# A change to a kernel

A Trainium2 kernel in raw Bass. Each change is traced through the code before it is run; then its result is given, and at the end why.

## The inputs

From the reference program:

~~~python
D_MODEL = 1024
BATCH = 1
SEQ = 256
DEPTH = 1
ATT_Q_HEADS = 8
ATT_KV_HEADS = 2
ATT_HEAD_DIM = 64
WINDOW = 128
ATT_BLOCK = 128
GLA_HEADS = 4
GLA_DK = 64
GLA_DV = 128
GLA_GATE_RANK = 16
GLA_GATE_NORMALIZER = 16.0
GLA_CHUNK = 64
N_EXPERTS = 32
TOP_K = 4
D_EXPERT = 1024
SWIGLU_LIMIT = 7.0
SWIGLU_ALPHA = 1.702
MOE_BLOCK = 128
NORM_EPS = 1e-6
ATT_WIDTH = ATT_Q_HEADS * ATT_HEAD_DIM
ATT_KV_WIDTH = ATT_KV_HEADS * ATT_HEAD_DIM
GLA_K_WIDTH = GLA_HEADS * GLA_DK
GLA_V_WIDTH = GLA_HEADS * GLA_DV
MIX_WIDTH = ATT_WIDTH + GLA_V_WIDTH
IN_SPLITS = (ATT_WIDTH, ATT_KV_WIDTH, ATT_KV_WIDTH, GLA_K_WIDTH, GLA_K_WIDTH, GLA_V_WIDTH, GLA_V_WIDTH, GLA_GATE_RANK)
IN_WIDTH = 2 * ATT_WIDTH + 2 * ATT_KV_WIDTH + 2 * GLA_K_WIDTH + 2 * GLA_V_WIDTH + GLA_GATE_RANK - ATT_WIDTH
D_FF = 2816
A_HEADS = 8
A_HEAD_DIM = 64
A_WIDTH = A_HEADS * A_HEAD_DIM
MOBA_BLOCK = 256
MOBA_TOPK = 3
Q_CHUNK = 64
G_GROUPS = 8
G_CHUNK = 128
G_WIDTH = 512
G_GROUP_DIM = G_WIDTH // G_GROUPS
def setup_inputs(seed=0):
    out = dict(first_inputs(seed))
    for name, value in second_inputs(seed + 1).items():
        if name != "x":
            out[name + "_2"] = value
    return out
def setup_inputs(seed=0):
    import zlib
    import numpy as np
    out = dict(_drawn_inputs(seed))
    spreads = {}
    factors = {'g_post_mix': 4.626,
     'g_post_ffn': 8.0,
     'g_gla_norm': 2.715,
     'sinks': 4.359,
     'b_router': 3.606,
     'b_mlp1': 7.807,
     'b_mlp2': 8.0,
     'ffn1_norm_2': 2.792,
     'mix_norm_2': 2.812,
     'gmlp_ln_g_2': 8.0,
     'gmlp_ln_b_2': 45.82,
     'gmlp_b_s_2': 3.798,
     'b_gate_2': 8.0,
     'ffn2_norm_2': 3.149}
    for name, (base, spread) in spreads.items():
        noise = np.random.default_rng([zlib.crc32(name.encode()), seed]).standard_normal(out[name].shape)
        drawn = base * np.exp(spread * noise) if base else spread * noise
        out[name] = __import__('jax').numpy.asarray(drawn.astype(out[name].dtype))
    for name, factor in factors.items():
        out[name] = (out[name] * factor).astype(out[name].dtype)
    return out
~~~

## The kernel

This version passes the check below. Parts that the changes do not touch are left out, as marked.

~~~python
from contextlib import ExitStack
import numpy as np
import concourse.bass as bass
from concourse import mybir
F32 = mybir.dt.float32
F32R = mybir.dt.float32r
BF16 = mybir.dt.bfloat16
I32 = mybir.dt.int32
U32 = mybir.dt.uint32
A = mybir.AluOpType
F = mybir.ActivationFunctionType
AX = mybir.AxisListType.X
# ... lines 13 to 34 left out
class Lane:
# ... lines 36 to 40 left out
    def __call__(self, fn, *after, sig=True):
        self.ops.append((flat(after) + ([(self.sem, self.n)] if self.serial and self.n else []), fn, sig))
# ... lines 43 to 50 left out
        for after, fn, sig in self.ops:
# ... lines 52 to 63 left out
        self.i, self.ap, self.src, self.arrived, self.before, self.free = i, ap, src, arrived, before, None
# ... lines 65 to 74 left out
    def add(self, src, *before):
        i = self.slots[self.pos]
        self.pos = (self.pos + 1) % len(self.slots)
        self.uses[i] += 1
        k = int(np.prod(src.shape[1:]))
        ap = self.ring[0:src.shape[0], i * SLOT:i * SLOT + k]
        if len(src.shape) == 3:
            ap = ap.rearrange("p (a b) -> p a b", a=src.shape[1])
        s = Slot(i, ap, src, (self.sems[i], 16 * self.uses[i]), (self.last[i], flat(before) + self.held[i]))
        self.held[i] = []
        self.last[i] = s
        self.items.append(s)
        return s
# ... lines 88 to 94 left out
        self.free = []
    def __getitem__(self, k):
        return self.t[k]
    def take(self):
        f, self.free = self.free, []
        return f
def first(nc, ctx, I, env):
    V, S, G, T = env.V, env.S, env.G, env.T
    at, banks, stream, sem = env.at, env.banks, env.stream, env.sem
    SC = env.scratch
    pk = at(env.p, [PK_N], F32)
    ident = at(env.q + 512, [128], F32)
# ... lines 107 to 119 left out
    env.ident, env.iota, env.identb, env.mask = ident, iota, identb, mask
# ... lines 121 to 126 left out
    xs = at(SC, [2, 1024], F32)
# ... lines 128 to 158 left out
    d_pk = stream.side(pk, I["pk"], sem("d_pk"))
    d_x = stream.side(x1, I["x"], sem("d_x"))
# ... lines 161 to 165 left out
    for j in (2, 0, 1, (1, 0, 2), 3, (1, 2, 4), 4, (1, 4, 6), 5, (1, 6, 8), 6, (2, 0, 3), 7, (2, 3, 6), 8, (2, 6, 8)):
        if isinstance(j, int):
            win[j] = stream.add(I["w_in"][j])
            if j == 0:
                d_wup = stream.side(wup, I["w_up"], sem("d_wup"))
# ... lines 171 to 177 left out
    d_b1 = [stream.side(bh[i], I["b_mlp1"][:, 1024 * i:1024 * i + 1024], sem(f"d_b1{i}"), lambda: t_b1_room)
# ... lines 179 to 238 left out
        bk.free = [b]
# ... lines 240 to 261 left out
        sqx.append(S(lambda e, t=t: e.activation(xs[:, t, :], x1[:, t, :], F.Square, accum_out=st[:, 24 + t:25 + t]),
                     d_x.arrived))
# ... lines 264 to 290 left out
        bk.free = [a]
        return a
    def mod_cols(q, bk, a):
        w = bk.take()
        for i in range(4):
            b = T(lambda e, i=i: e.transpose(bk[:, 128 * i:128 * i + 128], Mrow[:, 128 * i:128 * i + 128], ident),
                  a, w, sig=(i == 3))
# ... lines 298 to 301 left out
        bk.free = [c]
# ... lines 303 to 344 left out
    def cols(j, c0, out, bk, w):
# ... lines 346 to 348 left out
        if j in t_w:
            h = wh[SPLIT.index(j) % 2]
            for kt in range(8):
                for x, y in ((h, hh), (h, hl), (wl[j], hh)):
                    a = T(lambda e, kt=kt, x=x, y=y, n=n: e.matmul(out, x[:, kt, cc], y[:, kt, :], start=(n == 0),
                                                                   stop=(n == 23)), t_w[j][c0 // 128], t_hp[kt], w,
                          sig=(n == 23))
# ... lines 356 to 361 left out
    def toks(j, c0, n, t, out, w):
        s = win[j]
        tt = slice(128 * t, 128 * t + 128)
        if j in t_w:
            h = wh[SPLIT.index(j) % 2]
            i = 0
            for kt in range(8):
                for x, y in ((h, hh), (h, hl), (wl[j], hh)):
                    a = T(lambda e, kt=kt, x=x, y=y, i=i: e.matmul(out, y[:, kt, tt], x[:, kt, :], start=(i == 0),
                                                                   stop=(i == 23)), t_w[j], t_hp[kt], w,
                          sig=(i == 23))
# ... lines 373 to 406 left out
        bk.free = [a]
# ... lines 408 to 415 left out
    def qk(c):
        bks = pair[c % 2]
        for bk in bks:
            w = bk.take()
            T(lambda e, bk=bk: e.matmul(bk[:, 0:384], identb, mask, start=True, stop=False, skip_group_check=True),
              t_mask, t_idb, w, sig=False)
        for hh, bk in enumerate(bks):
            r = slice(64 * hh, 64 * hh + 64)
            T(lambda e, bk=bk, r=r: e.matmul(bk[:, 0:128], qT[r, c, 0:128], kT[r, 0:128], start=False, stop=True,
                                             skip_group_check=True), t_q[c], t_kT, sig=False)
# ... lines 426 to 462 left out
    def turn(c):
        tr = []
        for hh, bk in enumerate(pair[c % 2]):
            w = bk.take()
            for i in range(3):
                a = T(lambda e, bk=bk, hh=hh, i=i: e.transpose(
                    bk[:, 128 * i:128 * i + 128], Pb[c % 2][:, hh, 128 * i:128 * i + 128], ident), t_sm[c], w,
                    sig=(i == 2))
# ... lines 471 to 475 left out
        b0.free, b1.free = [e0], [e1]
        t_PT[c] = [e0, e1]
    def values(c):
        bk = pair[c % 2][0]
        w = bk.take()
        for t in range(2):
            for hh in range(2):
                r = slice(64 * hh, 64 * hh + 64)
                for kb in range(t + 1):
                    a = T(lambda e, t=t, hh=hh, r=r, kb=kb: e.matmul(
                        bk[r, 128 * t:128 * t + 128], av[:, kb, r],
                        PT[:, hh, 128 * (t + kb):128 * (t + kb) + 128], start=(kb == 0), stop=(kb == t),
                        skip_group_check=True, tile_position=(0, 64 * hh)), t_PT[c], t_av, w)
        t_pv[c] = a
        t_att[c] = V(lambda e: e.tensor_copy(mixT[:, c, :], bk[:, 0:256]), a)
        bk.free = [t_att[c]]
# ... lines 492 to 500 left out
    for kt in range(8):
        j = kt % 4
        a = T(lambda e, kt=kt, j=j: e.matmul(banks[6][32 * j:32 * j + 32, 0:256], wga[:, kt, :], h1T[:, kt, :],
                                             start=(kt < 4), stop=(kt >= 4), skip_group_check=True,
                                             tile_position=(0, 32 * j)), t_h[kt], w, sig=(kt == 7))
    t_ga = S(lambda e: e.activation(gaT, banks[6][:, 0:256], F.Identity, bias=ident[:, 16:17]), a, t_id)
# ... lines 507 to 512 left out
    for t in range(2):
        a = T(lambda e, t=t: e.matmul(banks[6][:, 256 * t:256 * t + 256], gaT[:, 128 * t:128 * t + 128],
                                      wup, start=True, stop=True), t_ga, d_wup.arrived, w6)
# ... lines 516 to 524 left out
    t_gq = S(lambda e: e.activation(gq, banks[7][:, :].rearrange("p (c n) -> p c n", c=2), F.Copy, scale=0.125), b)
# ... lines 526 to 536 left out
    values(0)
# ... lines 538 to 549 left out
    t_gk = S(lambda e: e.activation(gk, banks[4][:, :].rearrange("p (c n) -> p c n", c=2), F.Copy), b)
# ... lines 551 to 553 left out
    t_km = G(lambda e: e.tensor_tensor(E1n, gk, E1n, A.mult), t_gk, e1n)
    t_qm = G(lambda e: e.tensor_tensor(E1, gq, E1, A.mult), t_gq, e1)
    dec = at(env.q + 1584 + 128, [8], F32)
    t_dec = V(lambda e: e.tensor_copy(dec, v4(E0)[:, :, 63]), e0)
    t_qe = [G(lambda e, x=x: e.tensor_tensor(qe[64 * x:64 * x + 64, x], gq[64 * x:64 * x + 64],
# ... lines 559 to 568 left out
    values(1)
# ... lines 570 to 578 left out
    for t in range(2):
        for hp in range(2):
            a = T(lambda e, t=t, hp=hp: e.transpose(banks[6][:, 128 * (2 * t + hp):128 * (2 * t + hp) + 128],
                                                    E2[:, hp, 128 * t:128 * t + 128], ident), t_kl, w6)
    t_klt = S(lambda e: e.activation(klt, banks[6][:, :].rearrange("p (t h c) -> p t h c", t=2, h=2), F.Copy), a)
# ... lines 584 to 592 left out
    t_gv = [S(lambda e: e.activation(gv[:, 0, :], banks[7][:, :], F.Copy), b),
            V(lambda e: e.tensor_copy(gv[:, 1, :], banks[4][:, :]), b)]
    banks[7].free, banks[4].free = [t_gv[0]], [t_gv[1]]
    values(2)
    t_gt1b = []
    def gt1_half(i):
        a = row_half(i, banks[6], diag, t_dg)
        a = S(lambda e: e.activation(gt1b[:, 512 * i:512 * i + 512], banks[6][:, :], F.Copy), a)
# ... lines 601 to 606 left out
    pt = lambda n: (n // 2, slice(64 * (n % 2), 64 * (n % 2) + 64))
    ab = [banks[0], banks[1]]
    w = [b.take() for b in ab]
    for hp in range(2):
        for n in range(4):
            for x in range(2):
                r = slice(64 * x, 64 * x + 64)
                a = T(lambda e, hp=hp, n=n, x=x, r=r: e.matmul(
                    ab[x][pt(n)[1], 64 * (2 * hp + n // 2):64 * (2 * hp + n // 2) + 64],
                    E1n[r, hp, 64 * n:64 * n + 64], E1[r, hp, 64 * n:64 * n + 64], start=True, stop=True,
                    skip_group_check=True), t_qm, t_km, w)
    t_AT = []
    for x in range(2):
        for p in range(2):
            r = slice(64 * p, 64 * p + 64)
# ... lines 622 to 630 left out
    def silu_up(j, bk, b):
        c = slice(512 * j, 512 * j + 512)
        a = S(lambda e: e.activation(gf[:, c], bk[:, :], F.Copy), b)
        bk.free = [a]
        ex = S(lambda e: e.activation(rso[:, c], gf[:, c], F.Exp, scale=-1.0), a, t_pv[3])
        return ex
    def silu_down(j, ex):
        c = slice(512 * j, 512 * j + 512)
# ... lines 639 to 644 left out
    values(3)
# ... lines 646 to 654 left out
    for hp in range(2):
        for n in range(3):
            for x in range(2):
                r = slice(64 * x, 64 * x + 64)
                t, rt = pt(n)
                h = 2 * hp + x
                a = T(lambda e, hp=hp, n=n, r=r, t=t, rt=rt, h=h: e.matmul(
                    kv(hp, n)[r], klt[rt, t, hp, r], gv[rt, t, 128 * h:128 * h + 128],
                    start=True, stop=True, skip_group_check=True), t_klt, t_gv, w)
# ... lines 664 to 674 left out
    for h in range(4):
        for t in range(2):
            o = banks[2 + h // 2][:, 256 * (h % 2) + 128 * t:256 * (h % 2) + 128 * t + 128]
            a = T(lambda e, h=h, t=t, o=o: e.matmul(o, gv[:, t, 128 * h:128 * h + 128],
                                                    AT[:, h % 2, 2 * (h // 2) + t, :], start=True, stop=False,
                                                    skip_group_check=True), t_AT, w, t_gv)
            for n in (2 * t, 2 * t + 1):
                if n:
                    a = T(lambda e, h=h, n=n, o=o: e.matmul(
                        o[:, 64 * (n % 2):64 * (n % 2) + 64], St[:, h // 2, n - 1, :],
                        qe[:, h % 2, h // 2, 64 * n:64 * n + 64], start=False, stop=True,
                        skip_group_check=True), t_qe, b)
# ... lines 687 to 689 left out
    def bias_part(i):
        c = slice(1024 * i, 1024 * i + 1024)
        h = bh[i]
        a = S(lambda e: e.activation(env.b1[0:32, c], h, F.Copy), d_b1[i].arrived)
        a = G(lambda e: e.tensor_tensor(h, h, env.b1[0:32, c], A.subtract), a)
        b = S(lambda e: e.activation(bm, h, F.Copy), a, t_PT[3], t_pv[3], env.t_b1[-1:])
        a = G(lambda e: e.tensor_tensor(h, h, bm, A.subtract), b)
        b = S(lambda e: e.activation(env.b1[32:64, c], bm, F.Copy), b)
        a = S(lambda e: e.activation(env.b1[64:96, c], h, F.Copy), a)
# ... lines 699 to 702 left out
    def project(kt, t, *after):
        s = wout[kt // 2]
        for i in range(2):
            a = T(lambda e, i=i: e.matmul(
                yb[2 * t + i][:, :], mixT[:, kt, 128 * t:128 * t + 128],
                s.ap[:, kt % 2, 512 * i:512 * i + 512], start=(kt == 0), stop=(kt == 7)), s.arrived, *after)
        s.free = a
# ... lines 710 to 713 left out
    def normed(i):
        o = banks[2 + i][:, :]
        c = slice(512 * i, 512 * i + 512)
# ... lines 717 to 720 left out
        bk.free = [b]
# ... lines 722 to 740 left out
    def residual(t, done, meanwhile=None):
        half = lambda i: slice(512 * i, 512 * i + 512)
# ... lines 743 to 769 left out
    def transposed(t, i):
        bk = tb[t][i]
        w = bk.take()
        for k in range(4):
            kt = 4 * i + k
            a = T(lambda e, k=k, kt=kt: e.transpose(bk[:, 128 * k:128 * k + 128],
                                                    x1[:, t, 128 * kt:128 * kt + 128], ident), t_x1[t][i], w)
        o, v = x1T[:, 4 * i:4 * i + 4, 128 * t:128 * t + 128], bk[:, :].rearrange("p (k n) -> p k n", k=4)
        if i:
            c = S(lambda e: e.activation(o, v, F.Copy), a, t_oo)
        else:
            c = V(lambda e: e.tensor_copy(o, v), a, t_oo)
        bk.free = [c]
        t_xT[t].append(c)
    def parts(t):
        x, rs = x1[:, t, :], ss[:, 14 + t:15 + t]
        a = S(lambda e: e.activation(xb[:, 0, t], x, F.Copy, scale=rs), t_rs[t], w_end)
        t_xb[0].append(a)
        if t:
            b = S(lambda e: e.activation(tmp[:, t, :], x, F.Copy, scale=rs), t_rs[t])
# ... lines 790 to 793 left out
    def second_part(t, a):
        t_xb[1].append(S(lambda e: e.activation(xb[:, 1, t], tmp[:, t, :], F.Copy), a))
# ... lines 796 to 811 left out
    def clear(t):
        for d in range(2):
            bk = banks[2 + 2 * t + d]
            w = bk.take()
            env.t_acc.append(T(lambda e, bk=bk: e.matmul(
                bk[:, :], zb[0:32, :], identb[0:32].unsqueeze(1).to_broadcast([32, 4, 128]),
                start=True, stop=True, skip_group_check=True), t_zb, t_idb, w))
    def route(t):
        bk = lgr[t]
        w = bk.take()
        for kt in range(8):
            j = kt % 4
            a = T(lambda e, kt=kt, j=j: e.matmul(bk[32 * j:32 * j + 32, 0:128], wrg[:, kt, :],
                                                 x1T[:, kt, 128 * t:128 * t + 128], start=(kt < 4), stop=(kt >= 4),
                                                 skip_group_check=True, tile_position=(0, 32 * j)),
# ... lines 827 to 833 left out
        bk.free = [t_lg[t]]
# ... lines 835 to 853 left out
        s_.free = t_y
    residual(1, t_y, lambda: best(0))
    clear(1)
# ... lines 857 to 861 left out
    clear(0)
# ... lines 863 to 880 left out
        bk.free = [env.t_cnt]
# ... lines 882 to 899 left out
    for i in (10, 11, 12, 0):
        stream.held[i] = flat([w_end])
    stream.held[RING - 3] = flat([t_oo])
    stream.held[RING - 2] = flat([t_oo, m2])
    stream.held[RING - 1] = flat(t_x1)
# ... lines 905 to 907 left out
def moe(nc, ctx, I, env):
    V, S, G, T = env.V, env.S, env.G, env.T
    at, banks, stream, sem = env.at, env.banks, env.stream, env.sem
    SC = env.scratch
    ident, iota, pos, Gt, xb, st = env.ident, env.iota, env.pos, env.Gt, env.xb, env.st
# ... lines 913 to 915 left out
    SGT = at(SC + 6656, [2, 256], F32)
    g, sg, l = [at(SC + 7296 + 512 * i, [512], F32) for i in range(3)]
    aT = at(SC + 8832, [4, 128], F32)
# ... lines 919 to 922 left out
    SGx = at(X + 160, [2, 128], F32)
    posx = at(X + 416, [2], F32)
    SGTx = at(X + 640, [256], F32)
    xTx = at(X + 896, [8, 32], F32)
    gx, sx, lx = [at(X + 1152 + 256 * i, [256], F32) for i in range(3)]
    aTx = at(X + 1920, [2, 128], F32)
    yx = at(X + 2176, [256], F32)
    b1, sel = env.b1, env.sel
    b2 = at(SC + 14080, [512], F32)
    gT = at(SC + 14592, [128], F32)
    acc = [[banks[2], banks[3]], [banks[4], banks[5]]]
    UG, UL, Y, M = banks[0], banks[1], banks[6], banks[7]
    gt2b = at(SC + 13056, [1024], F32)
    diag = at(SC + 14080, [8, 128], F32)
    env.gt2b = gt2b
    w1, w2 = {}, {}
# ... lines 939 to 946 stand in the diff
    t_iox = G(lambda e: e.iota(iotx, [[0, 4], [1, 32]], base=1, channel_multiplier=0,
                               allow_small_or_imprecise_dtypes=True), env.t_x1, env.t_xb)
    def start(e):
        w = M.take()
        for j in range(4):
            a = T(lambda e, j=j: e.matmul(M[32 * j:32 * j + 32, 0:128], Gt[:, j // 2, :], ident, start=True,
                                          stop=True, skip_group_check=True, tile_position=(0, 32 * j)), env.t_G, w)
        t_gT = V(lambda e: e.tensor_copy(gT, M[:, 0:128]), a, env.t_y)
        M.free = [t_gT]
        for j in range(4):
            r = slice(32 * j, 32 * j + 32)
            a = T(lambda e, j=j, r=r: e.matmul(acc[j // 2][j % 2][:, :], gT[r, :], b2[r, :], start=False, stop=True,
                                               skip_group_check=True, tile_position=(32 * j, 0)),
                  t_gT, [d.arrived for d in d_b2], scat[e // 2 - 2])
            t_acc.append(a)
    t_acc = env.t_acc
    gathered, sg_read, t_S, t_SG, t_xT, t_SGT, t_ysb, scat = {}, {}, {}, {}, {}, {}, {}, {}
# ... lines 964 to 980 left out
    def gather(e):
        w = M.take()
        todo = [(kt, t, p) for kt in range(8) for p in range(3) for t in range(2)]
        if e == 0:
            todo.sort(key=lambda k: (k[2], k[1]))
        for n, (kt, t, p) in enumerate(todo):
            a = T(lambda q, kt=kt, t=t, p=p, n=n: q.matmul(
                M[:, 64 * kt:64 * kt + 64], xb[:, p, t, 128 * kt:128 * kt + 128], Sb[e % 2][:, t, :],
                start=(n == 0), stop=(n == 47), skip_group_check=True), env.t_xb[p][t], t_S[e],
                w, sig=(n == 47))
        gathered[e] = a
        gm = env.gm2.unsqueeze(2).to_broadcast([128, 8, 64])
        sh = env.sh2.unsqueeze(2).to_broadcast([128, 8, 64])
        m = M[:, :].rearrange("p (k s) -> p k s", k=8)
        t_xT[e] = []
        for h in ((slice(0, 4), slice(4, 8)) if e == 0 else (slice(0, 8),)):
            x = xT[e % 2][:, h]
            b = V(lambda q, h=h, x=x: q.tensor_tensor(x, m[:, h], gm[:, h], A.mult), a, up.get(e - 2), env.t_gm2)
# ... lines 999 to 1013 stand in the diff
            for d in range(2):
                a = T(lambda q, t=t, d=d: q.matmul(acc[t][d][:, :], SGT[:, d, 128 * t:128 * t + 128], ysb[:, d, :],
                                                   start=False, stop=True, skip_group_check=True),
                      t_ysb[p], t_SGT[p], t_acc)
                done.append(a)
        scat[p] = a
        env.t_acc_done = [done[0:2], done[2:4]]
    up, aT_free = {}, []
    def gemm1(e):
        w = UG.take() + UL.take()
        for U, o in ((UG, 0), (UL, 1)):
            for j in range(2):
                T(lambda q, U=U, o=o, j=j: q.matmul(
                    U[64 * j:64 * j + 64, :], sel[:, e:e + 1].to_broadcast([96, 64]),
                    b1[:, 1024 * j + o:1024 * j + 1024:2], start=True, stop=False, skip_group_check=True,
                    tile_position=(0, 64 * j)), env.t_b1, env.t_sel, w, sig=False)
        for kt in range(8):
            s = w1[e][kt]
            for U, o in ((UG, 0), (UL, 1)):
                for j in range(2):
                    a = T(lambda q, U=U, o=o, j=j, s=s, kt=kt: q.matmul(
                        U[64 * j:64 * j + 64, :], xT[e % 2][:, kt, :], s.ap[:, 1024 * j + o:1024 * j + 1024:2],
                        start=False, stop=(kt == 7), skip_group_check=True, tile_position=(0, 64 * j)),
                        s.arrived, t_xT[e][kt], sig=(o == 1 and j == 1))
            s.free = a
        up[e] = a
        b = V(lambda q: q.tensor_scalar(g, UG[:, :], LIMIT, None, A.min), a)
        UG.free = [b]
# ... lines 1042 to 1067 stand in the diff
        b = V(lambda q: q.tensor_copy(ysb[rows[1], 1, :], Y[rows[1], :]), a, b)
        t_ysb.setdefault(e // 2, []).append(b)
        Y.free = [b]
    xs, ys = sem("xs"), sem("ys")
    cnt = env.cnt
    regs = {}
    def steps(e, first):
        out = []
        ps = lambda t: posx[:, t:t + 1]
        if first:
            out.append(("G", lambda q: q.tensor_scalar(posx, pos[:, :, e], -64.0, None, A.add)))
        else:
            out.append(("G", lambda q: q.tensor_scalar(posx, posx, -32.0, None, A.add)))
        for t in range(2):
            out.append(("G", lambda q, t=t: q.tensor_scalar(Sx[:, t, :], iotx[:, 0:32], ps(t), None, A.is_equal)))
        for t in range(2):
            out.append(("G", lambda q, t=t: q.tensor_scalar(SGx[:, t, :], iotx, ps(t), Gt[:, t, e:e + 1],
                                                            A.is_equal, A.mult)))
        def pe_gather(q):
            for kt in range(8):
                n = 0
                for t in range(2):
                    for p in range(3):
                        q.matmul(M[:, 32 * kt:32 * kt + 32], xb[:, p, t, 128 * kt:128 * kt + 128], Sx[:, t, :],
                                 start=(n == 0), stop=(n == 5), skip_group_check=True)
                        n += 1
            for t in range(2):
                a = q.transpose(M[:, 256 + 128 * t:256 + 128 * t + 128], SGx[:, t, :], ident)
# ... lines 1096 to 1099 left out
        m = M[:, 0:256].rearrange("p (k s) -> p k s", k=8)
        out.append(("V", lambda q: q.tensor_tensor(xTx, m, gm, A.mult)))
        out.append(("V", lambda q: q.tensor_tensor(xTx, xTx, sh, A.add)))
        out.append(("V", lambda q: q.tensor_copy(SGTx, M[:, 256:512])))
        def pe_up(q):
            for j in range(4):
                q.matmul(Y[32 * j:32 * j + 32, :], sel[:, e:e + 1].to_broadcast([96, 32]),
                         b1[:, 512 * j:512 * j + 512], start=True, stop=False, skip_group_check=True,
                         tile_position=(0, 32 * j))
            for kt in range(8):
                q.wait_ge(*w1[e][kt].arrived)
                for j in range(4):
                    a = q.matmul(Y[32 * j:32 * j + 32, :], xTx[:, kt, :], w1[e][kt].ap[:, 512 * j:512 * j + 512],
                                 start=False, stop=(kt == 7), skip_group_check=True, tile_position=(0, 32 * j))
            return a
        out.append(("T", pe_up))
        out.append(("V", lambda q: q.tensor_scalar(gx, Y[:, 0:512:2], LIMIT, None, A.min)))
        out.append(("S", lambda q: q.activation(sx, gx, F.Sigmoid, scale=ALPHA)))
        out.append(("V", lambda q: q.tensor_scalar(lx, Y[:, 1:512:2], LIMIT, -LIMIT, A.min, A.max)))
        out.append(("V", lambda q: q.scalar_tensor_tensor(lx, lx, 1.0, gx, A.add, A.mult)))
        out.append(("V", lambda q: q.tensor_tensor(lx, lx, sx, A.mult)))
        n_up = len(out)
        def pe_turn(q):
            for c in range(2):
                a = q.transpose(Y[:, 128 * c:128 * c + 128], lx[:, 128 * c:128 * c + 128], ident)
            return a
        out.append(("T", pe_turn))
        out.append(("S", lambda q: q.activation(aTx, Y[:, 0:256].rearrange("p (c n) -> p c n", c=2), F.Copy)))
        def pe_down(q):
            for f in range(8):
                j, c = divmod(f, 2)
                q.wait_ge(*w2[e][j].arrived)
                for d in range(4):
                    a = q.matmul(UL[32 * d:32 * d + 32, 0:256], aTx[:, c, 32 * j:32 * j + 32],
                                 w2[e][j].ap[:, c, 256 * d:256 * d + 256], start=(f == 0), stop=(f == 7),
                                 skip_group_check=True, tile_position=(0, 32 * d))
            return a
        out.append(("T", pe_down))
        out.append(("S", lambda q: q.activation(yx, UL[:, 0:256], F.Copy)))
        for h in range(2):
            def pe_scatter(q, h=h):
                for t in range(2):
                    for d in (h, h + 2):
                        a = q.matmul(acc[t][d // 2][:, 256 * (d % 2):256 * (d % 2) + 256],
                                     SGTx[32 * d:32 * d + 32, 128 * t:128 * t + 128], yx[32 * d:32 * d + 32, :],
                                     start=False, stop=True, skip_group_check=True, tile_position=(32 * d, 0))
                return a
            out.append(("T", pe_scatter))
        return out, n_up
# ... lines 1149 to 1169 left out
    def extras(e, todo, k0, k1, past0, before):
        n = len(todo)
        whole = k0 == 0 and k1 == n
        def run(name):
            first_waits = flat([env.t_cnt, before, t_acc, env.t_b1])
            def f(q):
                c, past = regs[name]
                q.reg_load(c, cnt[0:1, e:e + 1])
                q.reg_mov(past, past0)
                with q.While(lambda: q.snap(c) > q.snap(past)):
                    if name == "T":
                        for sm, val in first_waits:
                            q.wait_ge(sm, val)
                    for k in range(k0, k1):
                        who, fn = todo[k]
                        if who == name:
                            q.wait_ge(xs, 4 + k)
                            fn(q).then_inc(xs, 1)
                    if k1 == n:
                        turn_over(name, q, n)
                    if whole:
                        q.reg_add(past, past, 32)
                    else:
                        q.reg_mov(past, 256)
            return f
        for name, lane in (("G", G), ("V", V), ("S", S), ("T", T)):
            lane.raw(run(name), env.t_cnt)
    choose(0)
    gather(0)
    env.the_gates()
    for e in range(NE):
        t0 = G(lambda q, e=e: q.tensor_scalar(posx, pos[:, :, e], -64.0, None, A.add), env.t_pos, t_iox)
        share(e)
        if e + 1 < NE:
            choose(e + 1)
        before = [UG.free, UL.free, Y.free, M.free, list(scat.values())[-1:]]
        turn, _ = steps(e, False)
        first_turn, n_up = steps(e, True)
        extras(e, turn, 0, len(turn), 96, before + [t0])
        extras(e, first_turn, 0, n_up, 64, before + [t0])
        ta = gemm1(e)
        if e == SPARE:
            start(e)
        if e % 2:
            gates(e // 2)
        elif e:
            scatter(e // 2 - 1)
        if e + 1 < NE:
            gather(e + 1)
        if e == SPARE + 2:
            a = env.row_diag(env.modT[:, 40:48], env.pkc("g_post_ffn"), diag, t_acc)
            a = [env.row_half(i, (UG, UL)[i], diag, a) for i in range(2)]
# ... lines 1222 to 1228 stand in the diff
    env.t_moe = scat[n]
    env.t_moe_all = [scat[n], t_ysb[n], t_xT[NE - 1], t_SGT[n], ta, t_SG[n]]
    k = stream.slots[stream.pos - 1]
    u = up[NE - 1]
    env.t_units = [u, [u, gathered[NE - 1]], u] + [env.t_moe_all] * 3
    env.t_ysb_last = t_ysb[n]
    env.last_slot = k
    env.acc = [acc[0][0], acc[0][1], acc[1][0], acc[1][1]]
UNITS = 6
PAIRS = [("g", 0), ("kq", 0), ("kq", 1), ("g", 1), ("kq", 2), ("g", 2), ("kq", 3)] + [("g", s) for s in range(3, 8)]
def second(nc, ctx, I, out, env):
    V, S, G, T = env.V, env.S, env.G, env.T
    at, banks, stream, sem = env.at, env.banks, env.stream, env.sem
    at_r = env.at_r
    SC = env.scratch
    LOW, MID, HI, GB = 0, 13 * SLOT, SC + 12288, 11 * SLOT
    ident, x1, st, mask, identb = env.ident, env.x1, env.st, env.mask, env.identb
# ... lines 1246 to 1286 left out
    stream.use(env.slots2)
    d_pk2 = stream.side(pk2[:, 0:40], I["pk2"], sem("d_pk2"))
    half = {}
    def load(src, keys):
        s = stream.add(src)
        s.free = []
        for k, key in enumerate(keys):
            half[key] = (s, s.ap.rearrange("p a b -> p (a b)")[:, 1024 * k:1024 * k + 1024])
    def ffn_stream(n):
        for s in range(11):
            for w in ("gate", "up", "down"):
                load(I[f"ffn{n}_w_{w}"][s], [(n, w, 2 * s), (n, w, 2 * s + 1)])
    ffn_stream(1)
    d_ws = stream.side(wsT, I["w_s"], sem("d_ws"), gone)
    d_ln = stream.side(lnb.rearrange("p a b -> p (a b)"), I["ln"].partition_broadcast(128), sem("d_ln"),
                       lambda: env.t_x2)
    bs = sem("d_bs")
    for x in range(2):
        d_bs = stream.side(bsb[64 * x:64 * x + 64], I["b_s"][x].partition_broadcast(64), bs, lambda: env.t_x2)
    for s in range(2):
        load(I["w_zu"][s], [("zu", 2 * s), ("zu", 2 * s + 1)])
    for s in range(4):
        load(I["w_v"][s], [("v", 2 * s), ("v", 2 * s + 1)])
    for w, s in PAIRS:
        if w == "kq":
            load(I["w_kq"][s], [("k", s), ("q", s)])
        else:
            load(I["w_g"][s], [("g", s, 0), ("g", s, 1)])
    for s in range(4):
        load(I["w_b"][s], [("b", 2 * s), ("b", 2 * s + 1)])
    for s in range(4):
        load(I["w_out2"][s], [("wo", 2 * s), ("wo", 2 * s + 1)])
    ffn_stream(2)
    d_fn = stream.side(fnb, I["final"].partition_broadcast(128), sem("d_fn"), lambda: env.t_mixed)
# ... lines 1321 to 1323 left out
    def split(key):
# ... lines 1325 to 1328 left out
        h = S(lambda e: e.activation(Wh[i], src, F.Copy), s.arrived, w)
        l = (G if key in ((1, "up", 0), (1, "gate", 1)) else V)(
            lambda e: e.tensor_tensor(Wl[i], src, f32(Wh[i]), A.subtract), h, s.arrived, w)
# ... lines 1332 to 1335 left out
        def __init__(self, keys, products, after=None):
# ... lines 1337 to 1357 left out
    def cols(key, o, w, h, l, tn, nk=8, part=0):
# ... lines 1359 to 1362 left out
        for k in range(nk):
            for a, b in ((wh, h), (wh, l), (wl, h)):
                r = T(lambda e, a=a, b=b, k=k, n=n: e.matmul(o, a[:, part * nk + k, :], b[:, k, :], start=(n == 0),
                                                             stop=(n == 3 * nk - 1)), th, tl, w,
                      tn[k] if len(tn) == nk else tn, sig=(n == 3 * nk - 1))
                n += 1
        return r
    def rows(key, bks, w, h, l, k, first, last, order=((0, 0), (0, 1), (1, 0), (1, 1))):
        i, th, tl = split_done[key]
        res = {}
        for t, c in order:
            tt = slice(128 * t, 128 * t + 128)
            cc = slice(512 * c, 512 * c + 512)
            for n, (a, b) in enumerate(((h, Wh[i]), (l, Wh[i]), (h, Wl[i]))):
                res[t, c] = T(lambda e, a=a, b=b, n=n, t=t, c=c, tt=tt, cc=cc: e.matmul(
                    bks[2 * t + c][:, :], a[:, k, tt], b[:, cc], start=(first and n == 0),
                    stop=(last and n == 2), skip_group_check=True), th, tl, w, sig=(n == 2))
# ... lines 1380 to 1405 left out
    def turned(gain, bks, xw):
        t_n.clear()
        for b in range(4):
            bk = bks[b]
            w = bk.take()
            for k in range(4):
                kt, t = 2 * b + k // 2, k % 2
                a = T(lambda e, bk=bk, k=k, t=t, kt=kt: e.transpose(
                    bk[:, 128 * k:128 * k + 128], x1[:, t, 128 * kt:128 * kt + 128], ident), xw[t][kt // 4], w)
            hs = [S(lambda e, k=k, b=b, bk=bk: e.activation(nh[:, 2 * b + k, :], bk[:, 256 * k:256 * k + 256], F.Copy,
                                                            scale=pkc(gain, 2 * b + k)), a, d_pk2.arrived,
# ... lines 1417 to 1426 left out
        t_dg = [V(lambda e, t=t: e.tensor_scalar(dg[t], ident, RS(t, 5), None, A.mult), a[t], env.t_rsb)
                for t in range(2)]
        def spread(bk=bks[3]):
# ... lines 1430 to 1433 left out
            env.t_rsb = [S(lambda e: e.activation(rsb, bk[:, 0:256], F.Copy), a, env.rsb_read)]
# ... lines 1435 to 1439 left out
    def ffn(n, order):
        ta, dn = {}, {}
        dw = []
        def gu(f):
# ... lines 1444 to 1449 left out
            def after(tok):
                p = f % 2
                z = gu_[p]
                a = V(lambda e: e.tensor_tensor(z, two(bk[:, :]), rs2, A.mult), tok, env.t_rsb, ta.get(f - 2))
                bk.free = [a]
                env.rsb_read = [a]
                b = S(lambda e: e.activation(sgm[:, p, :], z[:, 0, :], F.Sigmoid), a, ta.get(f - 2))
# ... lines 1457 to 1459 left out
                h = S(lambda e: e.activation(ah[:, i, :], act[:, p, :], F.Copy), a, dn.get(f - NA))
                ta[f] = V(lambda e: e.tensor_tensor(al[:, i, :], act[:, p, :], f32(ah[:, i, :]), A.subtract),
# ... lines 1462 to 1465 left out
        def down(f):
            def products():
                if f == 0:
                    dw.extend(t for b in d_bank for t in b.take())
                dn[f] = rows((n, "down", f), d_bank, [dw, ta[f]], ah, al, f % NA, f == 0, f == 21,
# ... lines 1471 to 1516 left out
    M = {}
    def mix_start():
        M["ws"] = G(lambda e: e.affine_select(out=wsT, in_=wsT, pattern=[[0, 8], [1, 128]], compare_op=A.is_ge,
                                              fill=0.0, base=0, channel_multiplier=-1), d_ws.arrived)
        M["mask"] = G(lambda e: e.memset(mask[:, 128:256], 0.0))
# ... lines 1522 to 1532 left out
    def qk(c):
        b2 = sets[c % 2]
        w = [b.take() for b in b2]
        for hh in range(2):
            T(lambda e, bk=b2[hh]: e.matmul(bk[:, 0:384], identb, mask, start=True, stop=False,
                                            skip_group_check=True), M["mask"], w, sig=False)
        for t in range(2):
            for hh in range(2):
                r = slice(64 * hh, 64 * hh + 64)
                a = T(lambda e, bk=b2[hh], r=r, t=t: e.matmul(
                    bk[:, 128 * t:128 + 256 * t], kq[r, c, 1, 128 * t:128 * t + 128], kq[r, c, 0, 0:128 + 128 * t],
                    start=False, stop=True, skip_group_check=True), tkq[c])
# ... lines 1545 to 1549 left out
        k4 = slice(4 * c, 4 * c + 4)
# ... lines 1551 to 1559 left out
        M["x", c] = x
    def shares(c):
        k4 = slice(4 * c, 4 * c + 4)
        b = V(lambda e: e.reciprocal(ssum[:, k4], ssum[:, k4]), M["x", c])
# ... lines 1564 to 1569 left out
    def turn(c):
        tr = []
        tb = sets[c % 2]
        for hh in range(2):
            w = tb[hh].take()
            for i in range(3):
                a = T(lambda e, hh=hh, i=i: e.transpose(tb[hh][:, 128 * i:128 * i + 128],
                                                        Pb[c % 2][:, hh, 128 * i:128 * i + 128], ident),
# ... lines 1578 to 1581 left out
        e1 = S(lambda e: e.activation(PT[:, 1, :], tb[1][:, 0:384], F.Copy), tr[1], pvd.get(c - 1))
        tb[0].free, tb[1].free = [e0], [e1]
        t_PT[c] = [e0, e1]
    def values(c):
        ob = sets[c % 2][0]
        w = ob.take()
        for t in range(2):
            for hh in range(2):
                r = slice(64 * hh, 64 * hh + 64)
                for kb in range(t + 1):
                    a = T(lambda e, t=t, hh=hh, r=r, kb=kb: e.matmul(
                        ob[r, 128 * t:128 * t + 128], vt[:, kb, 128 * c + 64 * hh:128 * c + 64 * hh + 64],
                        PT[:, hh, 128 * (t + kb):128 * (t + kb) + 128], start=(kb == 0), stop=(kb == t),
                        skip_group_check=True, tile_position=(0, 64 * hh)), t_PT[c], t_v, w)
        pvd[c] = a
        h = S(lambda e: e.activation(oh[:, c, :], ob[:, 0:256], F.Copy), a, env.t_down)
        l = V(lambda e: e.tensor_tensor(ol[:, c, :], ob[:, 0:256], f32(oh[:, c, :]), A.subtract), h)
        ob.free = [l]
        t_o.append(l)
    t_v, t_zv, t_o = [], [], []
    vb = [banks[4], banks[6], banks[5], banks[7]]
    def vjob(k):
# ... lines 1604 to 1606 left out
        def after(tok):
            if k == 7:
                for t in range(2):
# ... lines 1610 to 1612 left out
                    t_zv.append(S(lambda e, t=t, rs=rs: e.activation(vn[:, t, :], vb[2 * t + 1][:, :], F.Copy,
# ... lines 1614 to 1627 left out
    def zu_out(i):
        bk = zub[i]
        a = V(lambda e: e.tensor_tensor(zuT[:, 2 * i:2 * i + 2, :], two(bk[:, :]), rs2, A.mult), M["zup", i],
              env.t_rsb)
        bk.free = [a]
        M["zu", i] = a
    def zujob(c, out=True):
        bk = zub[c // 2]
        def products():
            w = bk.take() if c % 2 == 0 else []
            M["zup", c // 2] = cols(("zu", c), bk[:, 256 * (c % 2):256 * (c % 2) + 256], w, nh, nl, t_n)
            return M["zup", c // 2]
# ... lines 1640 to 1645 left out
    def later(fn):
        if M.get("sigmoids"):
            for f in waiting:
                f()
            waiting.clear()
# ... lines 1651 to 1665 left out
    def sigmoid(c):
        for x in range(2):
            t_sig[c] = S(lambda e, x=x: e.activation(sgt[c][:, x, :], sgt[c][:, x, :], F.Sigmoid,
                                                     bias=pkc("b_gate", 8 * x + c)), t_lg[c], d_pk2.arrived)
    def sigmoids():
        S.raw(lambda e: e.preload_act_table_set("sigmoid_and_others"))
        M["sigmoids"] = True
        later(None)
    def bjob(c):
# ... lines 1675 to 1679 left out
        def after(tok):
# ... lines 1681 to 1684 left out
            a = V(lambda e: e.tensor_tensor(m, pm[:, 0:256], pm[:, 256:512], A.add), a, t_m.get(c - 2), M["nx"])
# ... lines 1686 to 1716 left out
    def spatial(i):
        mb = bbk[i]
        w = mb.take()
        for y in range(2):
            for t in range(2):
                for x in range(2):
                    g = 4 * i + 2 * y + x
                    a = T(lambda e, y=y, t=t, x=x, g=g: e.matmul(
                        mb[64 * x:64 * x + 64, 256 * y + 128 * t:256 * y + 128 * t + 128],
                        vn[:, t, 64 * g:64 * g + 64], wsT[:, g, :], start=True, stop=True,
                        skip_group_check=True, tile_position=(0, 64 * x)), M["nx"][t], M["ws"], w)
# ... lines 1728 to 1732 left out
        mb.free = [b]
# ... lines 1734 to 1801 left out
def build(nc, I, out):
    with ExitStack() as ctx:
# ... lines 1804 to 1829 left out
        env.V, env.S, env.G, env.T = [Lane(sem(f"n_{n}"), n == "pool") for n in ("dve", "act", "pool", "pe")]
        env.stream = Stream(arena, [sem(f"w_{i}") for i in range(RING)], RING)
# ... lines 1832 to 1842 left out
        def _(sp):
            for s in env.stream.items:
# ... lines 1845 to 1849 left out
                sp.dma_start(s.ap, s.src).then_inc(s.arrived[0], 16)
# ... lines 1851 to 1933 left out
~~~

## The check

Each version is built for the chip and then run in the instruction-level simulator with its race detector on. The run must end, and the outputs must be finite and agree with the reference within bounds. A version can fail by a data race, a semaphore race, a deadlock, NaN or inf, wrong values, a read of memory that it has not written, or a refusal by the build. The simulator fills memory that was never written with NaN and refuses most reads of bytes that still belong to an earlier tile.

## Change 1, to the kernel above

~~~diff
--- before.py
+++ after.py
@@ -939,8 +939,8 @@
     stream.use(list(range(5, 13)) + [0, 13, 14, 1, 2, 3, 4, 15])
     for e in range(NE):
         w1[e] = [stream.add(I["w_mlp1"][e, 128 * k:128 * k + 128, :]) for k in range(8)]
-        w2[e] = [stream.add(I["w_mlp2"][e, 256 * k:256 * k + 256, :].rearrange("(a p) n -> p a n", p=128))
-                 for k in range(4)]
+        w2[e] = {k: stream.add(I["w_mlp2"][e, 256 * k:256 * k + 256, :].rearrange("(a p) n -> p a n", p=128))
+                 for k in (0, 2, 1, 3)}
         if e == SPARE - 1:
             d_b2 = [stream.side(b2[32 * j:32 * j + 32], I["b_mlp2"][:, 512 * (j % 2):512 * (j % 2) + 512],
                                 sem(f"d_b2{j}"), env.t_y) for j in range(4)]
@@ -999,15 +999,15 @@
             t_xT[e] += [V(lambda q, h=h, x=x: q.tensor_tensor(x, x, sh[:, h], A.add), b)] * (h.stop - h.start)
         M.free = [b]
     def gates(p):
-        w = UL.take()
+        w = Y.take()
         for x in range(2):
             for t in range(2):
-                a = T(lambda q, t=t, x=x: q.transpose(UL[:, 256 * x + 128 * t:256 * x + 128 * t + 128],
+                a = T(lambda q, t=t, x=x: q.transpose(Y[:, 256 * x + 128 * t:256 * x + 128 * t + 128],
                                                       SG[:, t, 64 * x:64 * x + 128], ident), t_SG[p], w)
         sg_read[p] = a
-        t_SGT[p] = S(lambda q: q.activation(SGT, UL[:, :].rearrange("p (x n) -> p x n", x=2), F.Copy), a,
+        t_SGT[p] = S(lambda q: q.activation(SGT, Y[:, :].rearrange("p (x n) -> p x n", x=2), F.Copy), a,
                      scat.get(p - 1))
-        UL.free = [t_SGT[p]]
+        Y.free = [t_SGT[p]]
     def scatter(p):
         done = []
         for t in range(2):
@@ -1042,26 +1042,35 @@
         c = S(lambda q: q.activation(sg, g, F.Sigmoid, scale=ALPHA), b)
         d = V(lambda q: q.tensor_scalar(l, UL[:, :], LIMIT, -LIMIT, A.min, A.max), a, aT_free)
         UL.free = [d]
-        d = V(lambda q: q.scalar_tensor_tensor(l, l, 1.0, g, A.add, A.mult), d)
-        return V(lambda q: q.tensor_tensor(l, l, sg, A.mult), c, d)
+        ta = []
+        for h in (slice(0, 256), slice(256, 512)):
+            b = V(lambda q, h=h: q.scalar_tensor_tensor(l[:, h], l[:, h], 1.0, g[:, h], A.add, A.mult), d)
+            ta.append(V(lambda q, h=h: q.tensor_tensor(l[:, h], l[:, h], sg[:, h], A.mult), c, b))
+        return ta
     def gemm2(e, ta):
-        w = UG.take()
-        for c in range(4):
-            a = T(lambda q, c=c: q.transpose(UG[:, 128 * c:128 * c + 128], l[:, 128 * c:128 * c + 128], ident), ta, w)
-        aT_free[:] = [a]
-        b = S(lambda q: q.activation(aT, UG[:, :].rearrange("p (c n) -> p c n", c=4), F.Copy), a)
-        UG.free = [b]
+        aT_free.clear()
+        t_aT = []
+        for i, U in enumerate((UG, UL)):
+            w = U.take()
+            for c in (2 * i, 2 * i + 1):
+                a = T(lambda q, c=c, U=U: q.transpose(U[:, 128 * (c % 2):128 * (c % 2) + 128],
+                                                      l[:, 128 * c:128 * c + 128], ident), ta[i], w)
+            aT_free.append(a)
+            t_aT.append(S(lambda q, i=i, U=U: q.activation(aT[:, 2 * i:2 * i + 2],
+                                                           U[:, 0:256].rearrange("p (c n) -> p c n", c=2), F.Copy),
+                          a))
+            U.free = [t_aT[i]]
         w = Y.take()
         rows = [slice(64 * (d ^ e % 2), 64 * (d ^ e % 2) + 64) for d in range(2)]
-        for f in range(8):
+        for n, f in enumerate((0, 1, 4, 5, 2, 3, 6, 7)):
             j, c = divmod(f, 4)
             s = w2[e][f // 2]
             for d in range(2):
                 r = rows[d]
-                a = T(lambda q, f=f, j=j, c=c, s=s, d=d, r=r: q.matmul(
+                a = T(lambda q, f=f, j=j, c=c, s=s, d=d, r=r, n=n: q.matmul(
                     Y[r, :], aT[:, c, 64 * j:64 * j + 64], s.ap[:, f % 2, 512 * d:512 * d + 512],
-                    start=(f == 0), stop=(f == 7), skip_group_check=True, tile_position=(0, r.start)),
-                    s.arrived, b, w, sig=(d == 1))
+                    start=(n == 0), stop=(n == 7), skip_group_check=True, tile_position=(0, r.start)),
+                    s.arrived, t_aT[c // 2], w, sig=(d == 1))
             if f % 2:
                 s.free = a
         b = S(lambda q: q.activation(ysb[rows[0], 0, :], Y[rows[0], :], F.Copy), a, scat.get(e // 2 - 1))
@@ -1222,7 +1231,7 @@
             env.t_gt2b = [S(lambda q, i=i: q.activation(gt2b[:, 512 * i:512 * i + 512], (UG, UL)[i][:, :], F.Copy),
                             a) for i in range(2)]
             UG.free, UL.free = [env.t_gt2b[0]], [env.t_gt2b[1]]
-        extras(e, first_turn, n_up, len(first_turn), 64, [UL.free, list(scat.values())[-1:]])
+        extras(e, first_turn, n_up, len(first_turn), 64, [UL.free, Y.free, list(scat.values())[-1:]])
         gemm2(e, ta)
     n = NE // 2 - 1
     scatter(n)
~~~

### Trace

1. Hunks in order.
 - (a) `w2[e]` becomes a dict, with stream slots added in the order 0, 2, 1, 3.
 - (b) `gates(p)` moves its four transposes and the SGT copy from bank 0/1's `UL` (bank 1) to `Y` (bank 6), including take and free.
 - (c) `gemm1` splits the last two V instructions over column halves of `l` and returns a two-entry list.
 - (d) `gemm2` puts activation transposes 0,1 in `UG` and 2,3 in `UL`, with two S copies into `aT`. The down products run over f in 0,1,4,5,2,3,6,7.
 - (e) The second `extras` call gains `Y.free` in its waits.

2. Hunk (a): can the ring order starve or mislabel a tile? The dict keys are row blocks, so `w2[e][f // 2]` still finds block f//2. f=0,1 uses key 0, f=4,5 key 2, f=2,3 key 1, f=6,7 key 3, which matches the load order. In `extras`, `pe_down` waits for `w2[e][j].arrived` for j 0..3. One expert holds 8+4=12 of the 16 slots named in `stream.use`, so all four can be resident before any is freed. Every key gets `s.free = a` at its odd f. Each ring slot still gets one load and one free token. No wait cycle arises here.

3. Hunk (c): values and order. `l` is first clipped whole by V (`d`). For each half, the first instruction waits on `d`, and the multiply waits on `c` (sigmoid on S) and on that half's `b`. Halves 0:256 and 256:512 cover 512 columns. The name `b` is rebound only after `UG.free = [b]` has stored the old token. All operands are SBUF fp32 at offsets starting in partition 0, which is legal for V. The list `ta` also enters `env.t_moe_all`. That list already nests `t_ysb[n]`, which is a list, and `flat` is applied to waits. This closes.

4. Hunk (d), transposes: U=UG, i=0 gives c=0,1 at columns 0 and 128, waiting on `ta[0]`. U=UL, i=1 gives c=2,3 at columns 0 and 128, waiting on `ta[1]`. Columns 256:512 of `l` are exactly c=2,3. The waits from `UG.take()` and `UL.take()` cover V's reads of UG and UL that write g and l, or the gt2b copies at `SPARE + 2`. S copies `aT[:, 0:2]` and `aT[:, 2:4]`. A product with c uses `t_aT[c // 2]`, so each half is awaited. `aT` is rewritten for the next expert only after later T transposes, and matmuls complete in program order on T, so the earlier reads of `aT` are over. `aT_free` holds both final transposes, and the next clip of `l` waits on both.

5. Hunk (d), accumulation: n=0 is f=0, with start on both row halves. Those halves are partitions 0-63 and 64-127, so they are different quadrants and neither start clears the other's bits. n=7 is f=7, with stop. `divmod(f, 4)` gives f=4 as j=1,c=0, f=2 as j=0,c=2 and f=7 as j=1,c=3. All eight products appear once. The values agree up to summation order.

6. Is `UL` safe against the optional turns? `pe_down` writes `UL[:,0:256]`, and S copies it to `yx`. `pe_scatter` on T waits on `xs` past that copy, so when T leaves the second part, the UL read is complete. `gemm2`'s UL transposes come later on T. This one holds by `q.wait_ge(xs, 4 + k)`.

7. Hunk (b) against the ordinary path, e=1: `Y.free` is left by `gemm2(0)` as its last V copy `b`, which itself waits on the S copy. `gates(0)` takes it, transposes into Y, S copies to SGT, and `Y.free=[t_SGT[0]]`. `gemm2(1)` then takes that. The same holds for e=31. The ordinary path is ordered.

8. Hunk (b) against the split optional turn. For an expert with count above 64, the first part runs k=0..n_up-1 before `gemm1(e)`. Its T step `pe_up` accumulates into Y. After it, V executes `tensor_scalar(gx, Y[:, 0:512:2], ...)` and `tensor_scalar(lx, Y[:, 1:512:2], ...)`. T has no step after `pe_up` in that part, and `if k1 == n: turn_over(...)` is skipped because k1 is n_up. T therefore leaves its While once `pe_up` is issued, without waiting on V's two reads of Y.

9. What does T meet next, for odd e such as 1 or 3? `gemm1(e)` waits on `env.t_b1`, `env.t_sel`, the UG and UL frees, `s.arrived` and `t_xT[e][kt]`. The UG and UL tokens come from expert e-1. `t_xT[e]` was made by `gather(e)` in the previous trip. The weight loads wait on earlier T frees or, where a slot is first used, on the older tokens in `stream.held`. None is a V token issued after the optional part. Next comes `gates(e // 2)`, whose transposes into Y wait on `t_SG[p]` and `w`. `w` is the Y token of `gemm2(e-1)`, older than the optional part. `t_SG` comes from `share(e)`, called before `extras`, with its body left out. No Lane token is minted inside the raw part, so no Y token stands for the gx and lx reads.

10. Could another wait supply the edge indirectly? `start(e)` waits on a V copy, but only at e == SPARE. `gather(e + 1)` follows `gates` in the issue order. The second `extras`, whose `pe_turn` wait on `xs` covers the lx steps, is also after `gates`. So for odd e other than possibly SPARE, V's reads of bank 6 and T's transposes into bank 6 are unordered. Gates formerly wrote UL, which the first part does not touch. The next T write to Y was then `pe_turn`, held by `xs`. The move opened this gap.

11. Hunk (e): `Y.free` in the second part orders `pe_turn` after the SGT copy reads Y. It is needed and correct, but it protects the later side only. It does nothing for reads in the first part. The first call's `before` was built with the older `Y.free` and covers only writes entering that part.

12. Does the path execute? 256 tokens times top 4 over 32 experts average 32 per expert. An odd expert above 64 is plausible, though no printed line fixes it. `gemm1` gives T about 36 full-width matmuls in which V usually finishes its reads, so the numbers would likely stay right. The Trainium skill says a T write and a V read of one bank and quadrant need a semaphore guard, and this pair has none.

13. Weighing: ring order, column halves, accumulation order and UL reuse all close. The one open fault is Y: V's gx/lx reads in the first optional part against the `gates` transposes for an odd expert. It depends on a count above 64. Where that occurs, the race detector should report the unordered bank access before any value comparison. The forecast is a data race, with some chance that no odd expert overflows.

Verdict before the run: it fails with a data race (chance of passing: 22 in 100).

### Result

The version failed with a data race.

~~~text
PsumBankConflict: PSUM bank conflict (core 0): PE WRITE(bank6) and the earlier DVE READ(bank6) both use PSUM bank 6, partitions 0-31, and nothing orders them: the earlier instruction is DVE instruction #210 and engine PE is only synchronized with DVE instructions through #208.
Prior Instruction I-7778 : DVE TensorScalarPtr wait:S[xs]>=16 out=[dt.float32@arena_49_set+48968:[[53200, 128], [1, 256]]] in=[dt.float32@bank6_set+1:[[512, 128], [2, 256]], 7, -7] op0=AluOpType.min reverse0=False op1=AluOpType.max reverse1=False apply_transpose=False is_tensor_scalar_addr=False is_scalar_tensor_tensor=False is_tensor_tensor_scan=False negate_second_output=False  update:S[xs]++1
Current Instruction I-14477 :  PE Matmult wait:S[n_dve]>=205 out=[dt.float32@bank6_set:[[512, 128], [1, 128]]] in=[dt.float32@arena_49_set+33416:[[53200, 128], [1, 128]], dt.float32@arena_49_set+43208:[[53200, 128], [1, 128]]] start_tensor_calc=True stop_tensor_calc=True is_transpose=True tile_size=(128, 128) tile_position=(0, 0)  update:S[n_pe]++1
~~~

## Trying a fix

Steps 8 to 10 found it: DVE #210 is the first part's `lx` read of bank 6 (`xs>=16`, k=12), I-14477 a `gates` transpose; PE knows DVE only through #208. T needs a wait covering that part's last step before leaving it, placed where `xs` is known.

~~~diff
--- before.py
+++ after.py
@@ -1197,4 +1197,6 @@
                     if k1 == n:
                         turn_over(name, q, n)
+                    elif name == "T":
+                        q.wait_ge(xs, 4 + k1)
                     if whole:
                         q.reg_add(past, past, 32)
~~~

After step `n_up - 1`, `xs` stands at `4 + n_up`, so T passes only after both DVE reads of Y. The next increment is T's own `pe_turn`, ordered after this wait, so no semaphore race should follow. The remaining first-part steps need nothing that T issues later, so a deadlock is unlikely. `Y.free` guards the second part. A pass is expected; left-out `turn_over` and a hidden second fault are the residual risks. Chance of passing: 87 in 100.

The patched version passed the check.

The pass confirms that the wait closes the race; the patched version was not run on a chip. It cures the fault with more order than needed. "T needs a wait covering that part's last step" is too strong: the `lx` clip is k=12, so a wait for `xs` at 17, still inside the first part, would order both reads (not run). T now also gives up overlapping `gemm1` with the first part's V and S tail, even for even experts.

## Why change 1 failed

The deciding rule, from the message and the Trainium skill's PSUM page: a T write and a V read of one bank and quadrant need an ordering. Before the change `gates` wrote `UL`, which the first part leaves alone, and the next T write to `Y` sat behind `xs`. On a chip an overlap would raise `PSUM_COLLISION`. The 36 matmuls of `gemm1` make one unlikely but guarantee nothing (not run).

The trace in hindsight. The forecast was right, by the right cause; steps 8 to 10 decided it and hold. Step 12 left open whether an odd expert exceeds 64, and the failing run settles that one did. Steps 9 and 10 leaned on the unprinted body of `share`; the message shows that it gave no edge. No second fault showed in the patched version.

To carry over. When a PSUM use moves to another bank next to hand-synchronized optional code, list that code's accesses, reads and writes alike, to the same quadrants of the new bank on the other engines, and find the wait that orders the moved use with each of them. A free-list token minted before the raw part does not cover them.
